# A change to a kernel

A Trainium2 kernel in Tile. Each change is traced through the code before it is run; then its result is given, and at the end why.

## The inputs

From the reference program:

~~~python
D_MODEL = 1024
BATCH = 1
SEQ = 256
DEPTH = 2
GRID_W = 64
CTX_LEN = 256
EPS = 1e-6
ROPE_BASE = 10000.0
Q_BLOCK = 128
MLA_HEADS = 8
MLA_Q_RANK = 256
MLA_KV_RANK = 256
MLA_NOPE = 64
MLA_ROPE = 32
MLA_V = 64
MLA_SCALE = (MLA_NOPE + MLA_ROPE) ** -0.5
DIFF_HEADS = 4
DIFF_DH = 64
SWA_HEADS = 8
SWA_KV_HEADS = 2
SWA_DH = 64
WINDOW = 128
SWA_BLOCK = WINDOW
D_FF = -(-8 * D_MODEL // (3 * 256)) * 256
N_BRANCH = 3
BRANCH_A = MLA_HEADS * MLA_V
BRANCH_B = DIFF_HEADS * 2 * DIFF_DH
BRANCH_C = SWA_HEADS * SWA_DH
KV_SPLITS = (MLA_KV_RANK, MLA_ROPE, 2 * DIFF_HEADS * DIFF_DH, DIFF_HEADS * 2 * DIFF_DH,
             SWA_KV_HEADS * SWA_DH, SWA_KV_HEADS * SWA_DH)
Q_SPLITS = (MLA_Q_RANK, 2 * DIFF_HEADS * DIFF_DH, SWA_HEADS * SWA_DH, N_BRANCH * D_MODEL)
KV_WIDTH = sum(KV_SPLITS)
IN_WIDTH = KV_WIDTH + sum(Q_SPLITS)
kernel_name = 'hybrid_mla_diff_swa_prefix_dit'
_drawn_inputs = setup_inputs
def setup_inputs(seed: int = 0) -> dict:
    key = jax.random.key(seed)
    ks = iter(jax.random.split(key, 32))
    L, D = DEPTH, D_MODEL
    def nrm(shape, std=1.0):
        return jax.random.normal(next(ks), shape, jnp.float32) * std
    def w(shape, fan_in, gain=1.0):
        return nrm(shape, gain * fan_in ** -0.5)
    def gain_vec(shape):
        return 1.0 + nrm(shape, 0.05)
    return {
        'x': nrm((BATCH, SEQ, D)),
        'c': nrm((BATCH, D)),
        'ctx': nrm((BATCH, CTX_LEN, D)),
        'c_ctx': nrm((D,)),
        'w_ada': w((L, D, 6 * D), D, 0.5),
        'b_ada': nrm((L, 6 * D), 0.05),
        'attn_pre_norm': gain_vec((L, D)),
        'attn_post_norm': gain_vec((L, D)),
        'ffn_pre_norm': gain_vec((L, D)),
        'ffn_post_norm': gain_vec((L, D)),
        'w_in': w((L, D, IN_WIDTH), D),
        'mla_q_norm': gain_vec((L, MLA_Q_RANK)),
        'w_uq': w((L, MLA_Q_RANK, MLA_HEADS * (MLA_NOPE + MLA_ROPE)), MLA_Q_RANK),
        'mla_kv_norm': gain_vec((L, MLA_KV_RANK)),
        'w_ukv': w((L, MLA_KV_RANK, MLA_HEADS * (MLA_NOPE + MLA_V)), MLA_KV_RANK),
        'diff_lambda': nrm((L, 4, DIFF_DH), 0.1),
        'diff_norm': gain_vec((L, 2 * DIFF_DH)),
        'swa_sink': nrm((L, SWA_HEADS), 0.5),
        'w_branch_a': w((L, BRANCH_A, D), BRANCH_A),
        'w_branch_b': w((L, BRANCH_B, D), BRANCH_B),
        'w_branch_c': w((L, BRANCH_C, D), BRANCH_C),
        'w_o': w((L, D, D), D),
        'w_gate_up': w((L, D, 2 * D_FF), D),
        'w_down': w((L, D_FF, D), D_FF),
    }
def setup_inputs(seed=0):
    import zlib
    import numpy as np
    out = dict(_drawn_inputs(seed))
    spreads = {}
    factors = {'ffn_post_norm': 2.788,
     'mla_q_norm': 8.0,
     'mla_kv_norm': 7.331,
     'diff_lambda': 6.965,
     'swa_sink': 200.0,
     'diff_norm': 8.0,
     'w_branch_c': 3.836}
    for name, (base, spread) in spreads.items():
        noise = np.random.default_rng([zlib.crc32(name.encode()), seed]).standard_normal(out[name].shape)
        drawn = base * np.exp(spread * noise) if base else spread * noise
        out[name] = jnp.asarray(drawn.astype(out[name].dtype))
    for name, factor in factors.items():
        out[name] = (out[name] * factor).astype(out[name].dtype)
    return out
~~~

## The kernel

This version passes the check below. Parts that the changes do not touch are left out, as marked.

~~~python
import math
from contextlib import ExitStack
import numpy as np
import concourse.bass as bass
import concourse.tile as tile
from concourse import mybir
from concourse._compat import with_exitstack
F32 = mybir.dt.float32
F32R = mybir.dt.float32r
BF16 = mybir.dt.bfloat16
AF = mybir.ActivationFunctionType
ALU = mybir.AluOpType
# ... lines 13 to 15 left out
P = 128
D = 1024
KD = D // P
# ... lines 19 to 27 left out
O_CKV, O_KR, O_DK, O_DV, O_SK, O_SV = 0, 256, 288, 800, 1312, 1440
# ... lines 29 to 67 left out
def trunk(ctx: ExitStack, tc: tile.TileContext, x, c, cx, c_ctx, w_ada, b_ada, attn_pre, attn_post,
          ffn_pre, ffn_post, w_in, q_norm, w_uq, kv_norm, w_ukv, diff_lambda, diff_norm, swa_sink,
          w_ba, w_bb, w_bc, w_o, w_gu, w_dn, const_a, const_b, out):
    nc = tc.nc
    cp = ctx.enter_context(tc.tile_pool(name="cp", bufs=1))
    wp = ctx.enter_context(tc.tile_pool(name="wp", bufs=2))
    bp = ctx.enter_context(tc.tile_pool(name="bp", bufs=1))
    sp = ctx.enter_context(tc.tile_pool(name="sp", bufs=2))
# ... lines 76 to 82 stand in the diff
        return bp.tile(shape, dt, tag="s8", bufs=11, name=name)
    def small(shape, name, bufs=3, dt=F32):
        return sp.tile(shape, dt, tag=name, bufs=bufs, name=name)
    def work():
        return sp.tile([P, 512], F32, tag="w2", bufs=7, name="work")
    ca = cp.tile([P, CA], F32, name="ca")
    nc.sync.dma_start(ca, const_a)
    ident, sel_f = ca[:, 0:128], ca[:, 128:130]
    vc = work()[:16, :P]
    nc.scalar.dma_start(vc[0:8], c.rearrange("o (t p) -> (o t) p", p=P))
    nc.scalar.dma_start(vc[8:16], c_ctx.rearrange("(t p) -> t p", p=P))
    vr = work()[:64, :P]
    nc.vector.memset(vr, 0.0)
    VAP, VFP, VQ, VKV, VDN = 0, 16, 32, 36, 40
    br = work()[:96, :P]
    nc.scalar.dma_start(br, b_ada.rearrange("l (t p) -> (l t) p", p=P))
# ... lines 99 to 107 left out
    def split_into(hi, lo, src, scale=None):
        if scale is None:
            nc.scalar.copy(hi, src)
# ... lines 111 to 116 left out
    def W(src, k, n, scale=None, keep=False, pieces=None, regroup=None):
        return {"src": pieces or [src], "k": k, "n": n, "scale": scale, "keep": keep, "regroup": regroup}
    def add(blocks, compute, tag=""):
        u = Unit(blocks, compute, tag)
        units.append(u)
        for b in blocks:
            b["unit"] = u
            flat.append(b)
    def do_load(b):
        r = wp.tile([P, 1024], F32, tag="raw", bufs=NRAW, name="raw")
# ... lines 127 to 132 left out
    def do_split(b):
# ... lines 134 to 136 left out
        else:
            hl = wp.tile([P, 2, 1024], F32R, tag="hl", bufs=NHL, name="hl")
        b["parts"] = [hl[:, i, :k * n].rearrange("p (k n) -> p k n", k=k) for i in range(2)]
        raw = b.pop("raw")
# ... lines 141 to 146 left out
        for o, c0, c1 in ((0, 0, m), (g * m, m, e)):
            hi, lo = (w[:, :, o:o + g * (c1 - c0)].rearrange("p k (g e) -> p k g e", g=g) for w in b["parts"])
            split_into(hi, lo, rv[:, :, :, c0:c1])
# ... lines 150 to 186 left out
    def flush():
        if fill["D"] is not None:
            for _ in fill["D"]:
                pass
        fill.update(D=None, acc=0.0)
    def start_fill(gen, rate):
        flush()
        fill.update(D=gen, n=rate, acc=0.0)
    def drive(n, side=None, ratio=1.0, at=()):
        acc, t, at = 0.0, 0.0, list(at)
        for _ in range(n):
            for cost in run_unit():
                fillers(cost)
                acc += cost * ratio
# ... lines 201 to 203 left out
                while side is not None and acc > 0:
# ... lines 205 to 207 left out
                    else:
                        acc -= v
        for _, f in at:
            f()
        if side is not None:
            for _ in side:
                pass
    def mm3(ps, a, b, asl, bsl, ks, first=True, last=True):
        for i, k in enumerate(ks):
            st, en = first and i == 0, last and i == len(ks) - 1
            nc.tensor.matmul(ps, lhsT=asl(a[0], k), rhs=bsl(b[0], k), start=st, stop=False)
            nc.tensor.matmul(ps, lhsT=asl(a[0], k), rhs=bsl(b[1], k), start=False, stop=False)
            nc.tensor.matmul(ps, lhsT=asl(a[1], k), rhs=bsl(b[0], k), start=False, stop=en)
            n = 1
            for s in ps.shape[1:]:
                n *= s
            yield 3 * n / 2400
    def now(gen):
        for _ in gen:
            pass
    def full(w, k):
        return w[:, k, :]
    def tok(t):
        return lambda w, k: w[:, k, t * P:(t + 1) * P]
    def cols(a, b):
        return lambda w, k: w[:, k, a:b]
    def rsqrt(ss, n, eps_n):
        r = small([P, n], f"rs{n}")
        nc.gpsimd.tensor_scalar(r, ss, eps_n, None, ALU.add)
        o = small([P, n], f"rq{n}")
        nc.gpsimd.tensor_tensor(o, r, mhalf[:, :n], ALU.pow)
        return o
    def sumsq(src, ss):
        j = work().bitcast(BF16)[:, :src.shape[-1]]
# ... lines 242 to 244 left out
    ps_ = bank("V")
# ... lines 246 to 249 left out
    def vectors():
        ps_ = bank("V")
# ... lines 252 to 257 left out
    def mod_finish(l, kind, q, m, pv):
        ns = pv.shape[-1]
        o = l * 48 + kind * 8 + 2 * q
        b = bt[:, o:o + 2].rearrange("p (f o) -> p f o", o=1).to_broadcast([P, 2, ns])
        mq = m[:, 2 * q:2 * q + 2, :ns]
        nc.vector.tensor_tensor(mq, pv, b, ALU.add)
        if kind in (1, 4):
            off = (VAP if kind == 1 else VFP) + 8 * l + 2 * q
            w = vt[:, off:off + 2].rearrange("p (f o) -> p f o", o=1).to_broadcast([P, 2, ns])
            nc.vector.scalar_tensor_tensor(mq, mq, 1.0, w, ALU.add, ALU.mult)
    def mod_tile(kind):
        return cp.tile([P, KD, 2], F32, tag=f"mod{kind}", name=f"mod{kind}")
    def ada_dve(l, kind, ns):
        gate = kind in (2, 5)
        m = bp.tile([P, 2, D], F32, tag="gw", bufs=1, name="gw") if gate else mod_tile(kind)
        mods[l, kind] = m
        src = w_ada[l]
        def raw(q, h):
            w = sp.tile([P, 4, 256], F32, tag="xt", bufs=2, name="aw")
            c0 = kind * D + q * 256
            nc.sync.dma_start(w, src[h * 512:(h + 1) * 512, c0:c0 + 256].rearrange("(k p) n -> p k n", p=P))
            return w
        nxt = raw(0, 0)
        for q in range(4):
            acc = sp.tile([P, 2, 256], F32, tag="acc", bufs=1, name="acc")
            if gate:
                bw = sp.tile([P, 2, 256], F32, tag="bw", bufs=1, name="bw")
                post = attn_post if kind == 2 else ffn_post
                c0 = kind * D + q * 256
                nc.sync.dma_start(bw[:, 0], b_ada[l:l + 1, c0:c0 + 256].to_broadcast([P, 256]))
                nc.sync.dma_start(bw[:, 1], post[l:l + 1, q * 256:(q + 1) * 256].to_broadcast([P, 256]))
            for h in range(2):
                w = nxt
                if (q, h) != (3, 1):
                    nxt = raw(q + h, 1 - h)
                for k in range(4):
                    for s in range(ns):
                        sc = siluc[:, s, 4 * h + k:4 * h + k + 1]
                        if h == 0 and k == 0:
                            nc.vector.tensor_scalar(acc[:, s], w[:, k], sc, None, ALU.mult)
                        else:
                            nc.vector.scalar_tensor_tensor(acc[:, s], w[:, k], sc, acc[:, s], ALU.mult, ALU.add)
                    yield 0.34 * ns
            yield 1.0
            yield 1.0
            ps = bank("T")
            if gate:
                for s in range(ns):
                    nc.tensor.matmul(ps[:, s * 256:(s + 1) * 256], lhsT=ones, rhs=acc[:, s], start=True, stop=True)
                pv = ps[:, :256 * ns].rearrange("p (s n) -> p s n", s=ns)
                mq = m[:, :ns, q * 256:(q + 1) * 256]
                nc.vector.tensor_tensor(mq, pv, bw[:, 0:1].to_broadcast([P, ns, 256]), ALU.add)
                for s in range(ns):
                    nc.vector.scalar_tensor_tensor(mq[:, s], mq[:, s], 32.0, bw[:, 1], ALU.mult, ALU.mult)
            else:
                n = 64 * ns
                for f in range(2):
                    for s in range(ns):
                        j = 32 * (f * ns + s)
                        nc.tensor.matmul(ps[j:j + 32, :P], lhsT=ones[:, :32], rhs=acc[:, s, f * P:(f + 1) * P], start=True, stop=True)
                sums = small([P, P], "sums", bufs=1)
                nc.scalar.copy(sums[:n], ps[:n, :P])
                yield 0.5
                ps = bank("T")
                nc.tensor.transpose(ps[:, :n], sums[:n], ident[:n, :n])
                mod_finish(l, kind, q, m, ps[:, :n].rearrange("p (f s z) -> p f s z", s=ns, z=32)[:, :, :, 0])
            yield 0.3
    def chain(*gens):
        for g in gens:
            yield from g
    cur = {}
    for t in range(4):
        src = cx if t < 2 else x
        cur[t] = src[0, (t % 2) * P:(t % 2 + 1) * P, :]
    def hT_tiles():
        return [bp.tile([P, KD, 512], F32R, tag="hT", bufs=2, name="hT") for _ in range(2)]
    def load_x(t):
        xt = sp.tile([P, D], F32, tag="xt", bufs=2, name="xt")
        nc.sync.dma_start(xt, cur[t])
        return xt
    def normed(xt):
        ss = small([P, 2], "ssn", bufs=4)
        for b in range(2):
            sumsq(xt[:, b * 512:(b + 1) * 512], ss[:, b:b + 1])
        sm = small([P, 1], "smn")
        nc.gpsimd.tensor_scalar(sm, ss[:, 0:1], ss[:, 1:2], D * EPS, ALU.add, ALU.add)
        r = small([P, 1], "rn")
        nc.gpsimd.tensor_tensor(r, sm, mhalf[:, :1], ALU.pow)
        xn = [work(), work()]
# ... lines 347 to 349 left out
    def transposed(xn, tag="T"):
        ps = bank(tag)
# ... lines 352 to 354 left out
    def modulate_T(xn, t, hT, col, ms, mb):
        s = 1 if t < 2 else 0
        for b in range(2):
            pv = transposed(xn[b], "TS"[b])
            f = work().rearrange("p (k n) -> p k n", k=4)
            ks = slice(4 * b, 4 * b + 4)
            for k in range(4):
                m, a = ms[:, 4 * b + k, s:s + 1], mb[:, 4 * b + k, s:s + 1]
                if b == 0:
                    nc.vector.tensor_scalar(f[:, k], pv[:, k], m, a, ALU.mult, ALU.add)
                else:
                    nc.scalar.activation(f[:, k], pv[:, k], AF.Identity, scale=m, bias=a)
            hi, lo = (w[:, ks, col:col + P] for w in hT)
            nc.scalar.copy(hi, f)
            (nc.gpsimd if b else nc.vector).tensor_tensor(lo, f, hi.bitcast(F32), ALU.subtract)
            yield 0.43
    def residual_early(y0):
        ss = small([P, 2], "ssy", bufs=5)
        sumsq(y0, ss[:, 0:1])
        return ss, y0
    def residual(t, early, y1, gw, xt):
        ss, y0 = early
        sumsq(y1, ss[:, 1:2])
        yg = [work(), work()]
        for h, y in enumerate((y0, y1)):
            nc.vector.tensor_tensor(yg[h], y, gw[:, 1 if t < 2 else 0, h * 512:(h + 1) * 512], ALU.mult)
        sm = small([P, 1], "smy")
        nc.gpsimd.tensor_scalar(sm, ss[:, 0:1], ss[:, 1:2], D * EPS, ALU.add, ALU.add)
        r = small([P, 1], "ry")
        nc.gpsimd.tensor_tensor(r, sm, mhalf[:, :1], ALU.pow)
        for h, g in enumerate(yg):
            hs = slice(h * 512, (h + 1) * 512)
            nc.vector.scalar_tensor_tensor(xt[:, hs], g, r, xt[:, hs], ALU.mult, ALU.add)
    xts = [sp.tile([P, D], F32, tag="xt", bufs=2, name="xt") for _ in range(2)] + [s8([P, D], F32, "xs") for _ in range(2)]
    zT = [s8([P, 4, 512], F32, "zT") for _ in range(2)]
    aws = {}
    def ada_load(kind, q):
        w = s8([P, 2, 4, 256], F32, "aw")
        for h in range(2):
            nc.sync.dma_start(w[:, h], w_ada[0, h * 512:(h + 1) * 512, kind * D + q * 256:kind * D + (q + 1) * 256]
                              .rearrange("(k p) n -> p k n", p=P))
        aws[kind, q] = w
# ... lines 397 to 404 left out
    hT = hT_tiles()
    mods[0, 1], mods[0, 0] = mod_tile(1), mod_tile(0)
    def first_norm():
        ss, xn, pt = {}, {}, {}
        def S(t):
# ... lines 410 to 420 left out
        def V(t):
            for b in range(2):
                dst = zT[b][:, :, t * P:(t + 1) * P]
# ... lines 424 to 430 left out
        ps = bank("S")
        for i, kind in enumerate((1, 0)):
# ... lines 433 to 440 left out
        ps = bank("S")
        for f in range(4):
            nc.tensor.matmul(ps[:, 2 * f:2 * f + 2], lhsT=asb[:, f * P:(f + 1) * P], rhs=sel_f, start=True, stop=True)
        for i, kind in ((1, 0), (0, 1)):
# ... lines 445 to 499 left out
    def constants():
        prepare(0)
        prepare(1)
        mk = work()[:, :256]
        nc.sync.dma_start(mk, const_b[:, 1024:1280])
        nc.sync.dma_start(sink, swa_sink.rearrange("l h -> (l h)").rearrange("(o n) -> o n", o=1).to_broadcast([P, DEPTH * 8]))
# ... lines 506 to 510 left out
    def rope(dst, ps, rows, cos, sin, mask):
        n = ps.shape[-1]
        sh = sp.tile([P, 256], F32, tag="rsh", bufs=2, name="rsh")[rows, :n]
        t1 = sp.tile([P, 256], F32, tag="rt1", bufs=2, name="rt1")[rows, :n]
# ... lines 515 to 517 left out
        nc.gpsimd.tensor_tensor(dst, t1, sh, ALU.add)
    def attend(steps):
        n = len(steps)
        d, e = steps[0].get("late", 4), steps[0].get("lag", 2)
        for j in range(n + d + 1):
            if j < n:
                steps[j]["S"]()
# ... lines 525 to 527 left out
            if 0 <= j - e < n and "T" in steps[j - e]:
                steps[j - e]["T"]()
                yield steps[j - e]["cost"][1]
            if 0 <= j - e - 1 < n and "V" in steps[j - e - 1]:
                steps[j - e - 1]["V"]()
# ... lines 533 to 536 left out
    def softmax_exp(st, ps, nk, sm, nm, floor=None):
# ... lines 538 to 540 left out
        st["p"] = work()
        nc.scalar.activation(st["p"][:, :nk], ps[:, :nk], AF.Exp, bias=nm, accum_out=sm)
    def p_T(st, nk, act):
        pt = bank("T")
        for k in range(nk // P):
            nc.tensor.transpose(pt[:, k * P:(k + 1) * P], st["p"][:, k * P:(k + 1) * P], ident)
        st["pT"] = work()
        if act:
            nc.scalar.copy(st["pT"][:, :nk], pt[:, :nk])
# ... lines 550 to 554 left out
            nc.tensor.matmul(av, lhsT=st["pT"][:, k * P:(k + 1) * P], rhs=v(k), start=k == 0, stop=k == n - 1)
    def out_T(o, f, oT, qts, scale=None):
        pt = bank("T")
        for i, t in enumerate(qts):
            nc.tensor.transpose(pt[:, i * P:(i + 1) * P], o[:, t], ident)
        n = P * len(qts)
        if f % 2 == 0:
            oT.append(s8([P, 2, 2, 512], F32R, "oT"))
        split_into(*[oT[f // 2][:, f % 2, j, 512 - n:512] for j in range(2)], pt[:, :n], scale)
    L = [{} for _ in range(DEPTH)]
    DUE = {0: {4: ("nt", 0), 6: ("nt", 1)}, 1: {0: ("nt", 2), 2: ("nt", 3), 4: ("nq", 0), 6: ("nq", 1)}, 4: {0: ("nq", 2), 2: ("nq", 3)}}
    ST = (2.0,3.5)
    FR = (0.42, 0.53, 0.21, 0.2)
    R1, R2, R3 = (0.9, 0.6), (0.45, 0.45), (0.75, 0.9)
    L[0]["hT"] = hT
    def head64_steps(l, env, bn, passes, qk, v, sinks, mask):
        qts = env["qts"]
        steps = []
        for f in range(4):
            hs = {}
            for t in qts:
                nk = 256 if t < 2 else 512
                pair = {}
                for m in range(2):
                    h = 2 * f + m
                    st = pair[m] = {"cost": (nk * passes / 2400, nk / P * 0.107, nk / P * 0.214), "late": 5, "lag": 3}
                    def S(st=st, h=h, t=t, nk=nk):
                        st["ps"] = bank("S")
# ... lines 583 to 585 left out
                            nc.tensor.matmul(st["ps"][:, :nk], lhsT=q, rhs=k, start=z == 0, stop=z == len(ops) - 1 and mk is None)
                        if mk is not None:
                            nc.tensor.matmul(st["ps"][:, mk[0] * P:(mk[0] + 1) * P], lhsT=identr, rhs=maskr[:, mk[1], :], start=False, stop=True)
                    def E(st=st, h=h, nk=nk, m=m, pair=pair):
                        if m == 0:
                            pair["sm"], pair["nm"] = small([P, 2], "sm2"), small([P, 2], "nm2")
# ... lines 592 to 596 left out
                        if sinks:
                            es = small([P, 2], "es")
                            nc.vector.tensor_tensor(es, nm, sk[0], ALU.add)
                            nc.scalar.activation(es, es, AF.Exp)
                            nc.vector.tensor_tensor(sm, sm, es, ALU.add)
                        rs = small([P, 2], "rsd")
# ... lines 603 to 609 left out
                    def T(st=st, nk=nk, m=m):
                        p_T(st, nk, m)
                    st.update(S=S, E=E, T=T)
                    if m:
                        def V(f=f, t=t, nk=nk, hs=hs, pair=pair):
                            if t == qts[0]:
                                hs["av"] = bank("V")
# ... lines 617 to 626 left out
                        st["V"] = V
# ... lines 628 to 632 left out
    def diff_steps(l, env):
        qts, nq = env["qts"], len(env["qts"])
        steps = []
        for h in range(4):
            hs = {}
            for i, t in enumerate(qts):
                nk = 256 if t < 2 else 512
                pair = {}
                for m in range(2):
                    st = {"cost": (nk * 2 / 2400, nk / P * 0.107, nk / P * 0.214), "late": 8, "lag": 3}
                    pair[m] = st
                    def S(st=st, h=h, t=t, nk=nk, m=m):
                        st["ps"] = bank("S")
                        ops = stacked(env["dQ", h], env["dA", h], env["dB"][:, h], m, t, nk)
                        for z, (q, k) in enumerate(ops):
                            nc.tensor.matmul(st["ps"][:, :nk], lhsT=q, rhs=k, start=z == 0, stop=z == 1)
                    def E(st=st, nk=nk, m=m, pair=pair):
                        if m == 0:
                            pair["sm"] = small([P, 2], "sm2")
                        softmax_exp(st, st["ps"], nk, pair["sm"][:, m:m + 1], small([P, 1], "nmd", bufs=4))
                        if m == 0:
                            return
                        rs = small([P, 2], "rsd")
# ... lines 656 to 660 left out
                    st.update(S=S, E=E)
                    if m == 1:
                        def T(st=st, nk=nk):
                            p_T(st, nk, 1)
                        def V(st=st, h=h, nk=nk, i=i, hs=hs):
                            if i == 0:
                                hs["av"] = bank("V")
                            weigh(st, nk, hs["av"][:, i * P:(i + 1) * P], lambda k: env["dv"][:, k, h * P:(h + 1) * P])
                            if i < nq - 1:
                                return
                            o = hs["o"] = work().rearrange("p (t e) -> p t e", e=P)
                            ob = o[:, qts[0]:4]
                            nc.scalar.copy(ob, hs["av"][:, :P * nq].rearrange("p (t e) -> p t e", e=P))
                            sq = work().rearrange("p (t e) -> p t e", e=P)
                            nc.gpsimd.tensor_tensor(sq[:, :nq], ob, ob, ALU.mult)
                            ssd = small([P, 4], "ssd")
                            nc.vector.tensor_reduce(ssd[:, :nq], sq[:, :nq], AX.X, ALU.add)
                            rq = rsqrt(ssd[:, :nq], nq, P * EPS)
                            nc.vector.tensor_tensor(ob, ob, rq.rearrange("p (t o) -> p t o", o=1).to_broadcast([P, nq, P]), ALU.mult)
                        st.update(T=T, V=V)
# ... lines 681 to 684 left out
    def mixers(l):
        env = L[l]
# ... lines 687 to 692 left out
        wl = w_in[l]
        def norm_T(ps, n, t, dst, wcol, extra=None):
            ss = small([P, 1], "ssn", bufs=4)
            sumsq(ps[:, :256], ss)
            rq = rsqrt(ss, 1, 256 * EPS)
            zn = work()
# ... lines 699 to 702 left out
            pt = bank("TS"[t % 2] if l else "S")
# ... lines 704 to 707 left out
            for i in range(2):
                src = pt[:, i * P:(i + 1) * P]
                o = [d[:, i, t * P:(t + 1) * P] for d in dst]
# ... lines 711 to 715 left out
        def kr_out(t, ps):
            dst = env["krT"][64:96, t * P:(t + 1) * P]
            if t < 2:
                nc.scalar.copy(dst, ps)
            else:
                cs = slice((t - 2) * P, (t - 1) * P)
                rope(dst, ps, slice(64, 96), c32[:, cs], s32[:, cs], SH8)
        def two_part(tag):
            t_ = s8([P, 2, 2, 512], F32R, tag)
            return [t_[:, 0], t_[:, 1]]
        CK = ((0, 3), (3, 6), (6, 8))
        def later(gens):
            for g in gens:
                next(g, None)
        if l == 0:
            def ckv(j):
# ... lines 732 to 738 stand in the diff
                        if j == 3:
                            env["nt", t] = norm_T(env["pc"][t], 288, t, env["ckvT"], 2, kr_out)
                            next(env["nt", t])
                return f
            def cq(j):
                def f(parts):
                    if j == 0:
                        env["cqT"] = two_part("cqT")
                        env["pq"] = [bank(tag) for tag in "TV"]
                    for t in range(4):
                        ps = env["pq"][t // 2][:, t % 2 * 256:t % 2 * 256 + 256]
                        yield from mm3(ps, [a[:, 2 * j:2 * j + 2] for a in env["hT"]], parts, tok(t), full, range(2),
                                       j == 0 and t % 2 == 0, j == 3 and t % 2 == 1)
                        if j == 3:
                            env["nq", t] = norm_T(ps, 256, t, env["cqT"], 0)
                            if t % 2:
                                next(env["nq", t - 1])
                                next(env["nq", t])
                return f
            for j in range(4):
                rows = wl[256 * j:256 * j + 256]
                add([W(rows[:, 0:288], 2, 288)], ckv(j), "ckv")
                add([W(rows[:, O_CQ:O_CQ + 256], 2, 256)], cq(j), "cq")
        else:
            def ck(t):
                def f(*parts):
                    if t == 2:
                        env["ck"] = parts
                        env["ckvT"], env["krT"] = two_part("ckvT"), s8([P, 512], F32, "krT")
                        env["cqT"] = two_part("cqT")
                    ps = bank()
                    for j, (k0, k1) in enumerate(CK):
                        yield from mm3(ps[:, :288], [a[:, k0:k1] for a in env["hT"]], env["ck"][j], tok(t), full, range(k1 - k0), j == 0, j == 2)
                    env["nt", t] = norm_T(ps, 288, t, env["ckvT"], 2, kr_out)
                    next(env["nt", t])
                    if t < 2:
                        return
                    ps = bank()
                    for j in range(2):
                        yield from mm3(ps[:, :256], [a[:, 4 * j:4 * j + 4] for a in env["hT"]], env["ck"][3 + j], tok(t), full, range(4), j == 0, j == 1)
                    env["nq", t] = norm_T(ps, 256, t, env["cqT"], 0)
                    next(env["nq", t])
                return f
            blocks = [W(wl[k0 * P:k1 * P, 0:288], k1 - k0, 288, keep=True) for k0, k1 in CK]
            blocks += [W(wl[512 * j:512 * j + 512, O_CQ:O_CQ + 256], 4, 256) for j in range(2)]
            for t in (2, 3, 0, 1):
                add(blocks if t == 2 else [], ck(t), "ck")
        def rotated(ps, n0):
            n = 512 - n0
            r = work()
            if n0 == 0:
                nc.scalar.copy(r[:, 0:256], ps[:, 0:256])
            rope(r[:, 256:512], ps[:, n - 256:n], slice(0, P), c64, s64, SH16)
            return r
        def proj_T(parts, n0):
            ps = bank()
            yield from mm3(ps[:, :512 - n0], parts, env["hT"], full, cols(n0, 512), range(KD))
            env["r"] = rotated(ps, n0)
        def stack_k(A, B, r):
            for m in range(2):
                rows, other = slice(64 * m, 64 * m + 64), slice(64 - 64 * m, 128 - 64 * m)
                nc.scalar.copy(A[rows, m], r[rows])
                nc.vector.tensor_tensor(B[rows], r[rows], A[rows, m].bitcast(F32), ALU.subtract)
                (nc.vector, nc.gpsimd)[m].tensor_copy(A[other, m], A[rows, m].bitcast(F32))
        def stack_q(Q, r, n0):
            cs = slice(n0, 512)
            for m in range(2):
                rows, other = slice(64 * m, 64 * m + 64), slice(64 - 64 * m, 128 - 64 * m)
                nc.scalar.copy(Q[rows, m, cs], r[rows, cs])
# ... lines 808 to 818 left out
            def f(parts):
                if h == 0:
                    env["dB"] = s8([P, 4, 512], F32R, "dB")
                qa = s8([P, 4, 512], F32R, "dQA")
                env["dQ", h], env["dA", h] = qa[:, 0:2], qa[:, 2:4]
                ps = bank()
                yield from with_due(mm3(ps, parts, env["hT"], full, full, range(KD)), h)
                stack_k(env["dA", h], env["dB"][:, h], rotated(ps, 0))
            return f
        def dq(h):
            def f(parts):
                yield from with_due(proj_T(parts, TQ0), 4 + h)
                stack_q(env["dQ", h], env["r"], TQ0)
# ... lines 832 to 834 left out
        def add_dq(h):
            add([W(wl[:, O_DQ + P * h:O_DQ + P * h + P], KD, P, 0.125)], dq(h), "dq")
# ... lines 837 to 840 left out
        def ukv(g):
            def f(parts):
                if g == 0:
                    env["mv"] = s8([P, 4, 512], F32, "mv")
                kT = env["kT", g] = s8([P, 4, 512], F32, "kT")
                for h in range(0, 4, 2):
                    ps = bank()
                    yield from mm3(ps, parts, env["ckvT"], cols(h * 64, h * 64 + 128), full, range(2))
                    nc.scalar.copy(kT[0:64, h, :], ps[0:64])
                    nc.scalar.copy(kT[0:64, h + 1, :], ps[64:128])
                for t in range(4):
                    ps = bank()
                    yield from mm3(ps[:, :256], env["ckvT"], parts, tok(t), cols(256, 512), range(2))
                    nc.vector.tensor_copy(env["mv"][:, t, g * 256:(g + 1) * 256], ps[:, :256])
                for h in range(4):
                    nc.vector.tensor_copy(kT[64:96, h, :], env["krT"][64:96])
            return f
        def uq(g):
            def f(parts):
                qT = env["qT", g] = s8([P, 4, 512], F32, "qT")
                for h in range(0, 4, 2):
                    ps = bank()
                    yield from mm3(ps[:, :NQ], parts, env["cqT"], cols(h * 64, h * 64 + 128), cols(TQ0, 512), range(2))
                    nc.scalar.copy(qT[0:64, h, TQ0:512], ps[0:64, :NQ])
                    nc.scalar.copy(qT[0:64, h + 1, TQ0:512], ps[64:128, :NQ])
                ps = bank()
                yield from mm3(ps[:, :NQ], parts, env["cqT"], cols(256, 384), cols(TQ0, 512), range(2))
                r = work()
                rope(r[:, :256], ps[:, NQ - 256:NQ], slice(0, P), c32, s32, SH8)
                for h in range(4):
                    rows = slice(32 * h, 32 * h + 32)
                    if not last:
                        nc.scalar.copy(qT[64:96, h, 0:256], ps[rows, 0:256])
                    nc.vector.tensor_copy(qT[64:96, h, 256:512], r[rows, :256])
            return f
        for g in range(2):
            add([W(w_ukv[l][:, g * 512:(g + 1) * 512], 2, 512, regroup=(4, 64))], ukv(g), "ukv")
            add([W(w_uq[l][:, g * 384:(g + 1) * 384], 2, 384, regroup=(4, 64))], uq(g), "uq")
# ... lines 879 to 885 left out
        def sk(parts):
            t_ = s8([P, 3, 512], F32R, "sk")
            env["sA"], env["sB"] = t_[:, 0:2], t_[:, 2]
            yield from proj_T(parts, 0)
            stack_k(env["sA"], env["sB"], env["r"])
        def sv(parts):
            ps = bank()
            yield from mm3(ps, parts, env["hT"], full, full, range(KD))
            env["vT"] = work()
            nc.scalar.copy(env["vT"], ps)
        def sv_T():
            env["sv"] = sp.tile([P, 512], F32, tag="sv", bufs=1, name="sv")
            pt = bank()
            for t in range(4):
                nc.tensor.transpose(pt[:, t * P:(t + 1) * P], env["vT"][:, t * P:(t + 1) * P], ident)
            nc.scalar.copy(env["sv"], pt)
        def sq(i):
            def f(parts):
                if i % 2 == 0:
                    env["sQ", i // 2] = s8([P, 2, 2, 512], F32R, "sQ")
                yield from proj_T(parts, TQ0)
                stack_q(env["sQ", i // 2][:, i % 2], env["r"], TQ0)
                if i == 0:
                    sv_T()
            return f
        def add_swa():
            add([W(wl[:, O_SK:O_SK + P], KD, P)], sk, "s")
            add([W(wl[:, O_SV:O_SV + P], KD, P)], sv, "s")
# ... lines 914 to 934 stand in the diff
                yield from mm3(ps[:, :NQ], parts, env["hT"], full, cols(TQ0, 512), range(KD))
                env["gt", i % 2] = work()[:, :NQ]
                nc.scalar.activation(env["gt", i % 2], ps[:, :NQ], AF.Tanh, scale=0.5)
            return f
        def branch(bi, i0):
            def f(parts):
                if bi == 0 and i0 == 0:
                    env["acc"] = [s8([P, 4, 512], F32, "acc") for _ in range(2)]
                if bi == 2 and i0 % 4 == 0:
                    env["mh", i0 // 4] = s8([P, 4, 512], F32R, "mh")
                    env["ml", i0 // 4] = s8([P, 4, 512], F32R, "ml")
                for j in range(2):
                    i = i0 + j
                    ps = bank()
                    oT = env["oT", "abc"[bi]]
                    yield from mm3(ps[:, :NQ], parts, (0, 1), cols(P * j, P * j + P),
                                   lambda w, k: oT[k // 2][:, k % 2, w, TQ0:512], range(4))
                    g, a = env["gt", j], env["acc"][i // 4][:, i % 4, TQ0:512]
                    nc.vector.scalar_tensor_tensor(g if bi else a, g, 1.0, ps[:, :NQ], ALU.add, ALU.mult)
                    if bi == 1:
                        nc.gpsimd.tensor_tensor(a, a, g, ALU.add)
                    if bi == 2:
                        nc.vector.tensor_tensor(g, a, g, ALU.add)
                        split_into(env["mh", i // 4][:, i % 4, TQ0:512], env["ml", i // 4][:, i % 4, TQ0:512], g, 0.5)
            return f
        for bi, wb in enumerate((w_ba, w_bb, w_bc)):
            for i in range(0, 8, 2):
                for j in range(2):
                    o = O_G + D * bi + P * (i + j)
                    add([W(wl[:, o:o + P], KD, P)], gate(i + j), "gate")
                add([W(wb[l][:, P * i:P * i + 256], 4, 256)], branch(bi, i), "branch")
            if bi == 0:
                add_swa()
        def wo(t):
            def f(*parts):
                first = t == qts[0]
                if first:
                    env["wo"] = parts
                    env["xt"] = {q: load_x(q) for q in qts[:2]}
                y = [bank(), bank()]
                order = [(k, hf) for k in range(KD) for hf in range(2)] if first else [(k, hf) for hf in range(2) for k in range(KD)]
                for k, hf in order:
                    a = [env[m, k // 4][:, k % 4, t * P:(t + 1) * P] for m in ("mh", "ml")]
                    b = [w[:, 0, hf * 512:(hf + 1) * 512] for w in env["wo"][k]]
                    yield from mm3(y[hf], a, b, lambda w, k: w, lambda w, k: w, [0], k == 0, k == KD - 1)
                    if (k, hf) == (KD - 1, 0):
                        early = residual_early(y[0])
                env["ch", t] = post(t, early, y[1])
                next(env["ch", t])
            return f
        def post(t, early, y1):
            xt = env["xt"][t]
            residual(t, early, y1, mods[l, 2], xt)
            xd = dp.tile([P, D], F32, name=f"xd{l}_{t}")
# ... lines 989 to 997 left out
            yield from modulate_T(xn, t, env["hF"], i * P, mods[l, 4], mods[l, 3])
        env["wo_blocks"] = [W(w_o[l][k * P:(k + 1) * P, :], 1, D, keep=k < KD - 1) for k in range(KD)]
        for t in qts:
            add(env["wo_blocks"] if t == qts[0] else [], wo(t), "wo")
        def gu(i, g):
            def f(parts):
                ps = env["gu", g] = bank()
                yield from mm3(ps[:, :NQ], parts, env["hF"], full, cols(0, NQ), range(KD))
                if g:
                    gu_out(i, env["gu", 0], env["gu", 1])
            return f
        def gu_first(*parts):
            h = NQ // 2
            pss = [bank() for _ in range(4)]
            for hf in range(2):
                for j in range(4):
                    yield from mm3(pss[j][:, hf * h:hf * h + h], parts[j], env["hF"], full, cols(hf * h, hf * h + h), range(KD))
                    if hf and j % 2:
                        gu_out(j // 2, pss[j - 1], pss[j])
        def gu_out(i, pg, pu):
            if i % 2 == 0:
                env["aT"] = s8([P, 2, 2, 512], F32R, "aT")
            aT = env["aT"]
            sg = work()[:, :NQ]
            nc.scalar.activation(sg, pg[:, :NQ], AF.Silu)
# ... lines 1023 to 1025 left out
        def wgu(i, g, keep=False):
            return W(w_gu[l][:, DFF * g + P * i:DFF * g + P * (i + 1)], KD, P, keep=keep)
        lead = 0 if last else 2
        if lead:
            add([wgu(0, 0), wgu(0, 1), wgu(1, 0), wgu(1, 1, True)], gu_first, "gu")
        for i in range(lead, NF):
            for g in range(2):
                add([wgu(i, g)], gu(i, g), "gu")
        KO = 14
        order = qts if last else [2, 3, 0, 1]
# ... lines 1036 to 1042 stand in the diff
                        yield from mm3(env["y", t, hf], [a[:, i * P:(i + 1) * P] for a in env["a", k + j]],
                                       [w[:, j, :] for w in parts], lambda w, k_: w, lambda w, k_: w, [0], k + j == 0,
                                       hf == 0 and k + j == NF - 1)
                if hf == 0 and k == NF - 2:
                    for t in order:
                        env["early", t] = residual_early(env["y", t, 0])
            return f
        def down_last(t):
            def f(*parts):
                i = qts.index(t)
                if t == order[0]:
                    env["dl"] = parts
                    env["xt"] = {q: load_x(q) for q in order[:2]}
                for k in range(KO, NF):
                    yield from mm3(env["y", t, 1], [a[:, i * P:(i + 1) * P] for a in env["a", k]],
                                   [w[:, k % 2, :] for w in env["dl"][(k - KO) // 2]], lambda w, k_: w, lambda w, k_: w, [0],
                                   False, k == NF - 1)
                env["ch", t] = post2(t)
                next(env["ch", t])
            return f
        def post2(t):
            xt = env["xt"][t]
            residual(t, env["early", t], env["y", t, 1], mods[l, 5], xt)
            i = order.index(t)
# ... lines 1067 to 1070 left out
            if t >= 2:
                xd = dp.tile([P, D], F32, name=f"xe{l}_{t}")
# ... lines 1073 to 1075 left out
            if i + 2 < len(order):
                env["xt"][order[i + 2]] = load_x(order[i + 2])
            if i == 0:
                L[l + 1]["hT"] = hT_tiles()
            yield 0
            yield from modulate_T(xn, t, L[l + 1]["hT"], t * P, mods[l + 1, 1], mods[l + 1, 0])
        for hf in range(2):
            for k in range(0, NF if hf == 0 else KO, 2):
                add([W(w_dn[l][k * P:(k + 2) * P, hf * 512:(hf + 1) * 512], 2, 512)], down(hf, k), "dn")
        blocks = [W(w_dn[l][k * P:(k + 2) * P, 512:1024], 2, 512, keep=True) for k in range(KO, NF, 2)]
        for t in order:
            add(blocks if t == order[0] else [], down_last(t), "dl")
    def prepare(l):
        env = L[l]
        lam_init = 0.8 - 0.6 * math.exp(-0.3 * l)
        dl = work()[:, :256].rearrange("p (a b) -> p a b", a=4)
        nc.sync.dma_start(dl, diff_lambda[l:l + 1].to_broadcast([P, 4, 64]))
        dpr = work()[:, :128].rearrange("p (a b) -> p a b", a=2)
        nc.vector.tensor_tensor(dpr, dl[:, 0::2, :], dl[:, 1::2, :], ALU.mult)
        dsm = small([P, 2], "dsm", bufs=1)
        nc.vector.tensor_reduce(dsm, dpr, AX.X, ALU.add)
        dex = small([P, 2], "dex", bufs=1)
        nc.scalar.activation(dex, dsm, AF.Exp)
        lam = env["lam"] = small([P, 1], "lam", bufs=2)
        nc.vector.tensor_scalar(lam, dex[:, 0:1], dex[:, 1:2], lam_init, ALU.subtract, ALU.add)
    def norm_weights(l):
        env = L[l]
        lam_init = 0.8 - 0.6 * math.exp(-0.3 * l)
        dnw = env["dnw"] = small([P, 1], "dnw", bufs=2)
        nc.vector.tensor_scalar(dnw, vt[:, VDN + l:VDN + l + 1], (1.0 - lam_init) * math.sqrt(128.0), None, ALU.mult)
        qnw = env["qnw"] = small([P, 4], "qnw", bufs=2)
# ... lines 1107 to 1117 left out
    for l in range(DEPTH):
        env = L[l]
# ... lines 1120 to 1137 left out
        if l == 0:
            start_fill(chain(ada_dve(0, 4, 2), ada_dve(0, 3, 2), ada_dve(0, 2, 2)), FR[0])
        else:
            start_fill(ada_dve(1, 2, 1), FR[2])
        drive(count(("ukv", "uq", "dk", "dq", "dv")), attend(mla), R1[l])
        drive(count(("gate", "branch", "s")) - 24, attend(diff_steps(l, env)), R2[l])
# ... lines 1144 to 1149 left out
        flush()
        for i, t in enumerate(qts):
            ch = L[l]["ch", qts[i - 1]] if i else None
            drive(1, at=[(9.2, lambda: next(ch, None)), (10.1, lambda: next(ch, None))] if i else ())
        ch = L[l]["ch", qts[-1]]
        if not last:
            drive(1, at=[(9.0, lambda: next(ch, None)), (9.9, lambda: next(ch, None))])
            start_fill(chain(ada_dve(0, 5, 2), ada_dve(1, 1, 2), ada_dve(1, 0, 2), ada_dve(1, 4, 1), ada_dve(1, 3, 1)), FR[1])
        else:
            next(ch, None)
# ... lines 1160 to 1167 stand in the diff
            drive(2)
        else:
            drive(1)
            drive(1)
            drive(1, at=[(4.0, lambda: next(L[0]["ch", 2], None)), (5.0, lambda: next(L[0]["ch", 2], None))])
            drive(1, at=[(4.0, lambda: next(L[0]["ch", 3], None)), (5.0, lambda: next(L[0]["ch", 3], None))])
            L[l]["ch"] = {t: L[0]["ch", t] for t in range(4)}
_INS = ["x", "c", "ctx", "c_ctx", "w_ada", "b_ada", "attn_pre_norm", "attn_post_norm", "ffn_pre_norm",
        "ffn_post_norm", "w_in", "mla_q_norm", "w_uq", "mla_kv_norm", "w_ukv", "diff_lambda", "diff_norm",
        "swa_sink", "w_branch_a", "w_branch_b", "w_branch_c", "w_o", "w_gate_up", "w_down"]
def kernel(**inputs):
    import concourse.bacc as bacc
    from concourse.bass_utils import run_bass_kernel_spmd
    nc = bacc.Bacc("TRN2", target_bir_lowering=False, num_devices=1)
    arrays, args = {}, []
    for name, a in [(n, inputs[n]) for n in _INS] + list(zip(("const_a", "const_b"), _constants())):
        a = np.ascontiguousarray(a)
        arrays[f"in_{name}"] = a
        args.append(nc.dram_tensor(f"in_{name}", a.shape, mybir.dt.from_np(a.dtype), kind="ExternalInput").ap())
    args.append(nc.dram_tensor("out_x", (1, NTOK, D), F32, kind="ExternalOutput").ap())
# ... lines 1188 to 1191 left out
~~~

## The check

Each version is built for the chip and then run in the instruction-level simulator with its race detector on. The run must end, and the outputs must be finite and agree with the reference within bounds. A version can fail by a data race, a semaphore race, a deadlock, NaN or inf, wrong values, a read of memory that it has not written, or a refusal by the build. The simulator fills memory that was never written with NaN and refuses most reads of bytes that still belong to an earlier tile. Tile gives a tile its slot at its first write; tiles of one tag take their slots in the order in which the code first writes them, while other ready work may be reordered; a deadlock over slots is found when the kernel is built.

## Change 1, to the kernel above

~~~diff
--- before.py
+++ after.py
@@ -76,7 +76,7 @@
     pp = ctx.enter_context(tc.tile_pool(name="pp", bufs=1, space=PSUM))
     dp = ctx.enter_context(tc.tile_pool(name="dp", bufs=1, space=DRAM))
     ctx.enter_context(tc.manual_schedule(engines={mybir.EngineType.PE, mybir.EngineType.SP}))
-    BANKS = {"g": 4, "S": 2, "T": 1, "V": 1}
+    BANKS = {"g": 3, "S": 2, "T": 2, "V": 1}
     def bank(tag="g"):
         return pp.tile([P, 512], F32, tag=tag, bufs=BANKS[tag], name=f"ps{tag}")
     def s8(shape, dt, name):
@@ -732,7 +732,7 @@
                 def f(parts):
                     if j == 0:
                         env["ckvT"], env["krT"] = two_part("ckvT"), s8([P, 512], F32, "krT")
-                        env["pc"] = [bank() for _ in range(4)]
+                        env["pc"] = [bank(tag) for tag in "gggT"]
                     for t in range(4):
                         yield from mm3(env["pc"][t][:, :288], [a[:, 2 * j:2 * j + 2] for a in env["hT"]], parts, tok(t), full,
                                        range(2), j == 0, j == 3)
@@ -914,21 +914,23 @@
             for i in range(4):
                 o = [O_SQ + 256 * g + 64 * i for g in range(2)]
                 add([W(None, KD, P, 0.125, pieces=[wl[:, a:a + 64] for a in o])], sq(i), "s")
-        def dv(j):
-            def f(parts):
-                if j == 0:
+        def dv(c):
+            def f(*parts):
+                if c == 0:
                     env["dv"] = s8([P, 4, 512], F32, "dv")
-                    env["pv"] = [bank() for _ in range(4)]
                 for t in range(4):
-                    yield from mm3(env["pv"][t], [a[:, 2 * j:2 * j + 2] for a in env["hT"]], parts, tok(t), full, range(2), j == 0, j == 3)
-                    if j == 3:
-                        if t % 2:
-                            nc.scalar.copy(env["dv"][:, t], env["pv"][t])
-                        else:
-                            nc.vector.tensor_copy(env["dv"][:, t], env["pv"][t])
+                    ps = bank()[:, :256]
+                    for j in range(2):
+                        yield from mm3(ps, [a[:, 4 * j:4 * j + 4] for a in env["hT"]], parts[j], tok(t), full, range(4), j == 0, j == 1)
+                    dst = env["dv"][:, t, c * 256:(c + 1) * 256]
+                    if t % 2:
+                        nc.scalar.copy(dst, ps)
+                    else:
+                        nc.vector.tensor_copy(dst, ps)
             return f
-        for j in range(4):
-            add([W(wl[256 * j:256 * j + 256, O_DV:O_DV + 512], 2, 512)], dv(j), "dv")
+        for c in range(2):
+            o = O_DV + 256 * c
+            add([W(wl[512 * j:512 * j + 512, o:o + 256], 4, 256) for j in range(2)], dv(c), "dv")
         def gate(i):
             def f(parts):
                 ps = bank()
@@ -1036,7 +1038,7 @@
         def down(hf, k):
             def f(parts):
                 if k == 0:
-                    for t, tag in zip(order, "gggg" if hf == 0 else "TSSV"):
+                    for t, tag in zip(order, "gggT" if hf == 0 else "TSSV"):
                         env["y", t, hf] = bank(tag)
                 for i, t in enumerate(qts):
                     for j in range(2):
@@ -1160,8 +1162,8 @@
             next(ch, None)
             start_fill(ada_dve(1, 5, 1), FR[3])
         drive(count(("gu",)))
+        flush()
         drive(NF // 2)
-        flush()
         drive(count(("dn",)))
         L[l]["ch"] = {}
         if last:
~~~

### Trace

1. The diff, hunk by hunk.
 - `BANKS`: "g" goes from 4 to 3 and "T" from 1 to 2. "S" stays 2 and "V" stays 1.
 - `ckv`: the fourth accumulator moves from tag "g" to tag "T".
 - `dv`: four units of 512 columns with four held banks become two units of 256 columns. Each unit has two 4x256 blocks and takes one "g" bank per token tile.
 - `down`: for hf 0 the tags go from "gggg" to "gggT".
 - The `flush()` moves ahead of `drive(NF // 2)`.

2. PSUM space. Each `bank` is [P, 512] F32, which is 2048 bytes, one bank. The sum is 3+2+2+1 = 8 banks. The Trainium skill's PSUM page gives 8 banks per partition, so the pool fits.

3. `ckv` and `cq` at l == 0. `env["pc"]` takes g, g, g, T, and `env["pq"]` takes `bank(tag) for tag in "TV"`. All three g, both T and the V are then held, and S is free. `norm_T` at l == 0 takes "S". For j = 0, 1, 2 nothing in the printed units asks for another g or T. At j = 3, `pc[t]` goes to `norm_T`. Its reads of the bank stand partly in lines left out, but the old code had its only T bank held here by `pq[0]` as well. No printed line in this phase needs a third T.

4. `dv` operands. A block is `wl[512*j:512*j+512, o:o+256]` with k = 4 and n = 256. That is 1024 elements per partition, the size of `raw` and of each half of `hl`. For j = 0, `hT` tiles 0 to 3 meet rows 0 to 511. For j = 1, tiles 4 to 7 meet rows 512 to 1023. `tok(t)` indexes k from 0 to 3 in `hT`, and `full` does so in `parts`. `f(*parts)` receives two pairs, as `ck` and `gu_first` receive several. The start flag falls at j == 0, i == 0 and the stop flag at j == 1, last i.

5. `dv` destinations. c = 0 writes columns 0 to 255 of each t, and c = 1 writes 256 to 511. The reader `env["dv"][:, k, h * P:(h + 1) * P]` covers h = 0 to 3, so all 512 columns are written. The tile is created at c == 0, before either write. Both copies read PSUM on ScalarE or VectorE, which the PSUM page allows. Eight banks are taken in turn from three, each released by its copy, so this part neither overlaps groups nor stalls for good.

6. Unit counts. `drive(count(("ukv", "uq", "dk", "dq", "dv")), ...)` counts by tag, so two "dv" units in place of four should be followed. The `- 24` applies to "gate", "branch", "s", which the diff leaves alone.

7. `down` at l = 0. `order` is [2, 3, 0, 1], so hf 0 holds g, g, g for tiles 2, 3, 0 and T for tile 1. hf 1 takes T, S, S, V. All eight banks are then held. Question: does `modulate_T` for tile 2, which takes "T" during the third `drive(1)`, find a bank? `y[1, 0]` holds one T until `residual(1, ...)`, but `y[2, 1]` was read by `residual(2, ...)` in the first `drive(1)`. Slots come from a free pool, so that second T bank serves. With the flush moved, no filler competes for T in the meantime.

8. The moved `flush()`. The remaining `ada_dve` steps run before hf 0 takes its banks. They take "T", "xt", "acc" and "sums", none of which the `down` units of hf 0 hold at that point. `load_x` comes later, in `down_last`. `mods[1, *]` are produced earlier than before, so their readers lose nothing.

9. Other users of tag "g", now with three banks. `ck`, `ukv`, `uq`, `dk`, `dq`, `sk`, `sv`, `sq`, `gate` and `branch` take one per product and read it promptly. `wo` takes `y = [bank(), bank()]`, two at a time, and a following token needs two more only after the earlier reads have freed some. `gu` takes two.

10. `gu_first` is unchanged and reads `pss = [bank() for _ in range(4)]`, four tiles of tag "g". It runs at l = 0, since `lead = 0 if last else 2` and `add([wgu(0, 0), wgu(0, 1), wgu(1, 0), wgu(1, 1, True)], gu_first, "gu")`. With h = NQ // 2, the loops run by hand as follows:
 - hf 0, j 0: first write of `pss[0]`, g slot 1.
 - hf 0, j 1: first write of `pss[1]`, g slot 2.
 - hf 0, j 2: first write of `pss[2]`, g slot 3.
 - hf 0, j 3: first write of `pss[3]`, which needs a fourth g slot.
 
 Question: can one of the first three be released before that? The only readers are `gu_out(j // 2, pss[j - 1], pss[j])`, under `if hf and j % 2`. The earliest is at hf 1, j 1, after `pss[0][:, h:2h]` and `pss[1][:, h:2h]` are written by matmuls that stand later in the code.

11. Could another order save it? `tc.manual_schedule(engines={mybir.EngineType.PE, ...})` keeps PE in the written order, so the hf 1 matmuls cannot go ahead of the hf 0, j 3 matmul. Even if they could, `pss[3]` is first written in its place among the tag's tiles, and the first three stay live until matmuls queued behind it. The fourth write waits for a release that waits for `gu_out`, which waits for PE instructions behind the waiting write. The cycle closes on every schedule, and Tile finds a slot cycle when the kernel is built.

12. Weighing. The `dv` rewrite, the T bank for `pc[3]`, the "gggT" tags and the moved flush close on their lines. The cut of "g" to three meets a unit in layer 0 that holds four g banks at once, a certain fault. The forecast is a deadlock over PSUM slots in `gu_first`, reported by the build before any value is computed.

Verdict before the run: it deadlocks (chance of passing: 3 in 100).

### Result

The version deadlocked.

~~~text
DeadlockException: Deadlock detected!
Tile raw_6003 (needed by I-6004, InstDMACopy from kernel.py::131) is waiting for a slot of tag 'raw' (without tag= or offset=, a tile's tag is its name) of pool 'wp' (bufs=3); all of that tag's slots are held by raw_5349, raw_5759, raw_5761.
Tile hl_5994 (needed by I-5995, InstTensorCopy from kernel.py::110) is waiting for a slot of tag 'hl' (without tag= or offset=, a tile's tag is its name) of pool 'wp' (bufs=3); all of that tag's slots are held by hl_5337, hl_5342, hl_5753.
Tile psg_5766 (needed by I-5839, InstMatmult from kernel.py::218) is waiting for a slot of tag 'g' of pool 'pp' (bufs=3); all of that tag's slots are held by psg_5763, psg_5764, psg_5765.
If the tiles on a line above must be live at the same time, raise bufs= for their tag or give some of them another tag.
  line 1190, in kernel: with tile.TileContext(nc) as tc:
~~~

## Trying a fix

Steps 10 and 11 found this fault. In the message's third slot line, psg_5763, psg_5764 and psg_5765 are pss[0] to pss[2], and psg_5766 is pss[3], needed by I-5839. The waits for 'raw' and 'hl' likely follow. One accumulator must leave tag "g".

~~~diff
--- before.py
+++ after.py
@@ -1011,5 +1011,5 @@
         def gu_first(*parts):
             h = NQ // 2
-            pss = [bank() for _ in range(4)]
+            pss = [bank(tag) for tag in "gggT"]
             for hf in range(2):
                 for j in range(4):
~~~

The fourth first write now takes a "T" slot, so gu_first can reach both gu_out calls. The banks still total eight. The last token's modulate_T also takes T and S inside this unit, but a second T slot remains, as many as the old kernel had free there, and the next ada_dve filler starts afterwards. What remains is a fault hidden so far: the two-block dv units, or a left-out line that takes banks or counts units. Chance of passing: 87 in 100.

The patched version passed the check.

The pass confirms that the fourth accumulator's "T" slot ends the wait, and that the two-block `dv` units and left-out lines named as risks bring no further fault in the simulator; the patched version was not run on a chip. The patch cures the fault for the check. It gives up one of the two "T" banks while `gu_first` runs, and keeps the rest of the change. No hunk was tested alone.

## Why change 1 failed

The rule is that tiles of one tag that must be live at once may not exceed its `bufs`. It is in the message's own advice, and the release condition follows from the code, where `gu_out` is the only printed reader. Before the change, `"g": 4` gave each of the four tiles its own slot.

On a chip. The build stops while the instructions are being ordered, so no program exists and nothing reaches a chip.

The trace in hindsight. The forecast was right, by the right cause. Step 10 decided it, by setting four tiles against three slots, and step 11 closed the cycle through the PE order. The second argument of step 11, that the cycle would close even if the hf 1 matmuls could go ahead, is false: those for `pss[0]` and `pss[1]` write tiles that already have their slots, so `gu_out` could then read both and free a slot for `pss[3]`. The fixed PE order is what closes the cycle. Step 2's sum, 3+2+2+1 = 8, holds. Step 6 rests on the left-out `count`, and step 3 partly on left-out lines of `norm_T`. The trace did not foresee the `raw` and `hl` waits. The "gggT" tags of `ckv` and `down`, the `dv` units and the moved `flush()` all stand in the patched version, so its pass answers the doubts of steps 3 to 8 for the simulator. The trace named no second fault, and the patched version met none.

To carry over. When a change lowers the slot count of a shared tag, find every place that takes several tiles of that tag before the first is released by its last use, including functions the diff leaves untouched, and compare the number held at once with the new count.
